# A change to a kernel

A Trainium2 kernel in raw Bass. Each change is traced through the code before it is run; then its result is given, and at the end why.

## The inputs

From the reference program:

~~~python
D_MODEL = 1024
BATCH = 1
SEQ = 512
DEPTH = 2
GLA_HEADS = 4
GLA_DK = 64
GLA_DV = 128
GLA_GATE_RANK = 16
GLA_GATE_TEMP = 16.0
GLA_CHUNK = 64
NSA_HEADS = 8
NSA_KV_GROUPS = 2
NSA_HPG = NSA_HEADS // NSA_KV_GROUPS
NSA_DH = 64
NSA_CMP_BLOCK = 32
NSA_CMP_STRIDE = 16
NSA_CMP_HIDDEN = 128
NSA_SEL_BLOCK = 64
NSA_TOPN = 16
NSA_WINDOW = 512
NSA_QBLOCK = 128
NSA_BRANCHES = 3
SGU_WIDTH = 2 * D_MODEL
SGU_GROUPS = 8
SGU_CHUNK = 128
FFN_HIDDEN = 4 * D_MODEL
NORM_EPS = 1e-6
NEG_BIG = -1e30
POS_BIG = 1e30
EVEN_PROJ_SIZES = (GLA_HEADS * GLA_DK, GLA_HEADS * GLA_DK, GLA_HEADS * GLA_DV, GLA_GATE_RANK, GLA_HEADS * GLA_DV, NSA_HEADS * NSA_DH, NSA_KV_GROUPS * NSA_DH, NSA_KV_GROUPS * NSA_DH, NSA_KV_GROUPS * NSA_DH, NSA_KV_GROUPS * NSA_DH, NSA_KV_GROUPS * NSA_DH, NSA_KV_GROUPS * NSA_DH, NSA_HEADS * NSA_BRANCHES)
EVEN_PROJ_WIDTH = sum(EVEN_PROJ_SIZES)
EVEN_MIX_WIDTH = GLA_HEADS * GLA_DV + NSA_HEADS * NSA_DH
DEPTH_2 = 1
GRID_W = 64
HEAD_DIM = 64
def setup_inputs(seed=0):
    out = dict(first_inputs(seed))
    for name, value in second_inputs(seed + 1).items():
        if name != "x":
            out[name + "_2"] = value
    return out
def setup_inputs(seed=0):
    import zlib
    import numpy as np
    out = dict(_drawn_inputs(seed))
    spreads = {}
    factors = {'nsa_gate_b': 4.689,
     'o_ln_g': 3.8,
     'o_ln_b': 22.564,
     'ln0_b_2': 2.8,
     'b_in_2': 8.0,
     'na_rpb_2': 42.814,
     'swa_sink_2': 64.0,
     'b_out_2': 3.355,
     'ln1_b_2': 2.782,
     'b_ff1_2': 6.871,
     'b_ff2_2': 3.332,
     'ln2_b_2': 2.795}
    for name, (base, spread) in spreads.items():
        noise = np.random.default_rng([zlib.crc32(name.encode()), seed]).standard_normal(out[name].shape)
        drawn = base * np.exp(spread * noise) if base else spread * noise
        out[name] = jnp.asarray(drawn.astype(out[name].dtype))
    for name, factor in factors.items():
        out[name] = (out[name] * factor).astype(out[name].dtype)
    return out
~~~

## The kernel

This version passes the check below. Parts that the changes do not touch are left out, as marked.

~~~python
from contextlib import ExitStack
import numpy as np
import concourse.bass as bass
from concourse import mybir
F32 = mybir.dt.float32
F32R = mybir.dt.float32r
BF16 = mybir.dt.bfloat16
ACT = mybir.ActivationFunctionType
ALU = mybir.AluOpType
AX = mybir.AxisListType
P = 128
T = 512
HT = T // 2
TB = T // P
D = 1024
KC = D // P
# ... lines 17 to 20 left out
HD = 64
# ... lines 22 to 31 left out
BASE, NP = {}, 0
# ... lines 33 to 35 left out
VEC, NV = {}, 0
# ... lines 37 to 39 left out
    VEC[_name] = NV
    NV += _n
CON, NC = {}, 0
# ... lines 43 to 63 left out
        _lo, _hi = max(0, _t - 1) * P, min(TB, _t + 2) * P
        PAIRS.append(("swa", _p, _t, _lo, _hi - _lo))
NU = len(PAIRS)
LAST_OF = {}
for _i, _u in enumerate(PAIRS):
# ... lines 69 to 74 stand in the diff
            i = n - first
            if name.startswith("ffn"):
                return "act" if i % 16 < 8 else "dve"
            if name == "sgu_in":
                return "gelu" if i < 16 else "dve"
# ... lines 80 to 83 left out
READS = {"act": [0], "dve": [0]}
for _n in range(NP):
    _r = panel_reader(_n)
    for _e in READS:
        READS[_e].append(READS[_e][-1] + (_r == _e))
NA_PAIRS = U_SWA - U_NA
BESIDE = set(range(BASE["mix2_in"] + 12, BASE["mix2_branch"]))
QUAD = (2, 3, 4, 5)
LED = ("ffn0", "ffn1", "mix2_in", "ffn2")
TAIL_AT = {"ffn0": 4, "sgu_out": 6, "ffn1": 7, "mix2_out": 9, "ffn2": 11}
NSA_FIRST, NSA_THEN = (7, 6, 4, 5), (2, 3, 0, 1)
BANK = []
# ... lines 96 to 130 left out
def build(nc, stream, x, vec, con, rope, cmp_pos, cmp_w1, cmp_w2, gate_w, w_s, b_s, rpb, mask, out, stop=None):
    with ExitStack() as ctx:
        sems = {}
        def sem(name):
            if name not in sems:
                sems[name] = ctx.enter_context(nc.semaphore(name))
            return sems[name]
# ... lines 138 to 153 left out
        spare = keep("spare", [P, T])
        rs = keep("rs", [P, T])
# ... lines 156 to 158 left out
        vecs = keep("vecs", [P, NV])
# ... lines 160 to 163 left out
        stat = keep("stat", [P, 16, 16])
# ... lines 165 to 167 left out
        def at(name, shape, kb, dt=F32):
            assert shared + int(kb * 1024) + int(np.prod(shape[1:])) * 4 <= nc.sbuf_usable_end, name
            return nc.alloc_sbuf_tensor_at(name, shape, dt, offset=shared + int(kb * 1024))
        xb = at("xb", [P, KC, 2, T], 0, F32R)
        acc = at("acc", [P, KC, T], 32)
# ... lines 173 to 178 stand in the diff
        g_v = at("g_v", [P, TB, T], 32)
        g_s = at("g_s", [P, 2 * TB, 2, P], 40)
        g_q = at("g_q", [P, 2, T], 48)
        g_k = at("g_k", [P, 2, T], 52)
# ... lines 183 to 228 left out
        ps = [ctx.enter_context(nc.psum_tensor(f"ps{i}", [P, T], F32)) for i in range(8)]
        ident = cons[:, CON["ident"]:CON["ident"] + P]
        mean_w = cons[:, CON["mean"]:CON["mean"] + P]
        def col(table, i=0):
            return vecs[:, VEC[table] + i:VEC[table] + i + 1]
        def con_col(name):
            return cons[:, CON[name]:CON[name] + 1]
# ... lines 236 to 238 left out
        taken = {"act": sem("act_taken"), "dve": sem("dve_taken")}
        setup = sem("setup")
        def act_split(act, n, more=0, panels_more=0):
# ... lines 242 to 247 left out
            nc.scalar.activation(ring[:, m % RING, 0], raw[:, m % RING], ACT.Copy).then_inc(hi_done, 1)
        def dve_split(dve, n, more=0):
# ... lines 250 to 253 left out
            nc.vector.tensor_tensor(ring[:, m % RING, 1], raw[:, m % RING], ring[:, m % RING, 0].bitcast(F32),
                                    ALU.subtract).then_inc(lo_done, 1)
        def pe_free_bank(pe, bank, n, more=0):
            before = [m for m in range(max(0, n - 64), n) if bank in BANKS[m]]
            if before and panel_reader(before[-1]) != "gelu":
                r = panel_reader(before[-1])
                pe.wait_ge(taken[r], READS[r][before[-1] + 1] + more)
# ... lines 261 to 263 left out
        def pe_panel(pe, n, operand, ready=None, more=0, free_more=0, blocks=range(KC), bank=None, free=True,
# ... lines 265 to 268 left out
            bank = ps[BANK[n]] if bank is None else bank
            blocks = list(blocks)
            for i, k in enumerate(blocks):
                if ready is not None:
                    pe.wait_ge(ready[0], ready[1] + k + 1)
# ... lines 274 to 286 left out
        def act_item(act, i, dst, src):
            act.wait_ge(sem("xf_ready"), i + 1)
            nc.scalar.activation(dst[:, 0], src, ACT.Copy).then_inc(sem("xhi_ready"), 1)
        def pool_item(pool, i, dst, src):
            pool.wait_ge(sem("xhi_ready"), i + 1)
            nc.gpsimd.tensor_tensor(dst[:, 1], src, dst[:, 0].bitcast(F32), ALU.subtract).then_inc(sem("xlo_ready"), 1)
# ... lines 293 to 297 left out
        def half(s):
            return slice(HT * s, HT * s + HT)
        def act_square(act, i, k, src):
            if 8 * i + k >= 2:
                act.wait_ge(sem("sq_summed"), 8 * i + k - 1)
            nc.scalar.activation(sq[:, k % 2], src, ACT.Square).then_inc(sem("sq_ready"), 1)
        def pool_squares(pool, i):
            for k in range(1, KC - 1):
                pool.wait_ge(sem("sq_ready"), 8 * i + k + 1)
                pool.wait_ge(sem("sq_summed"), 8 * i + (k if k > 1 else 0))
                nc.gpsimd.tensor_tensor(part[:, :], sq[:, 0] if k == 1 else part[:, :], sq[:, k % 2], ALU.add)\
                    .then_inc(sem("sq_summed"), 2 if k == 1 else 1)
        def pe_squares(pe, i):
            pe.wait_ge(sem("sq_summed"), 8 * i + 7)
            nc.tensor.matmul(ps[7][:, :], mean_w, part[:, :], start=True, stop=False)
            pe.wait_ge(sem("sq_ready"), 8 * i + 8)
            nc.tensor.matmul(ps[7][:, :], mean_w, sq[:, 1], start=False, stop=True).then_inc(sem("sq_summed"), 1)
        STEPS = ([("rs", 0), ("step", 0), ("out", 0), ("step", 1), ("split", 0), ("step", 2), ("out", 1), ("step", 3),
                  ("out", 2), ("out", 3), ("split", 1), ("step", 4), ("step", 5), ("split", 2), ("step", 6), ("split", 3),
                  ("step", 7), ("last", 0)],
                 [("rs", 1)] + [("step", k) for k in range(7)] + [("split", 4), ("step", 7), ("last", 1), ("split", 5),
# ... lines 319 to 325 stand in the diff
                    n, bank = n0 + q, q // 2 + (0 if s else 4)
                    if s == 0:
# ... lines 328 to 334 stand in the diff
                                                  stop=(k == KC - 1 and w == 1))
                    if s == 1:
                        mm.then_inc(panel_done, 1)
                    elif q % 2 == 1:
                        mm.then_inc(sem("tail_a"), 1)
                    after(s, q)
        def pe_hold(pe, bank, count):
            for _ in range(count):
                nc.tensor.matmul(bank[:, :], ident, cons[:, CON["scan"]:CON["scan"] + HT], start=True, stop=True)
        HOLD = {"ffn0": (0, 3), "ffn1": (0, 3), "mix2_in": (7, 9), "ffn2": (3, 3)}
        def pe_quad(pe, name, ready, after):
            n0 = BASE[name]
            for s in range(2):
                for k in range(KC):
                    if s == 0 and k % 2 == 0:
                        pe.wait_ge(lo_done, n0 + k // 2 + 1)
                    if k == 0:
                        if s == 0:
                            pe_free(pe, n0 + 1)
                        pe_hold(pe, ps[QUAD[1]][:, half(s)], HOLD[name][s])
                    pe.wait_ge(*ready(s, k))
                    for c in range(4):
                        if s == 0 and k == 0:
                            pe_free(pe, n0 + c)
# ... lines 359 to 373 left out
        def tail_out(eng, name, s, p):
            n0, t0 = tail_base(name)
            if s == 0:
                eng.wait_ge(sem("tail_out"), t0 + p + 1)
            else:
                eng.wait_ge(taken["dve"], READS["dve"][n0 + 2 * p + 2])
        def dve_tail(dve, name, s, p, dst):
            n0, t0 = tail_base(name)
            if s == 0:
                dve.wait_ge(sem("tail_a"), t0 + p + 1)
            else:
                dve.wait_ge(panel_done, n0 + 2 * p + 2)
            src = ps[p if s else 4 + p][:, :].rearrange("p (c t) -> p c t", c=2)
            two = dst[:, 4 + 2 * p:6 + 2 * p, half(s)]
            ins = nc.vector.tensor_tensor(two, two, src, ALU.add)
            if s == 0:
                ins.then_inc(sem("tail_out"), 1)
            else:
                ins.then_inc(taken["dve"], 2)
        def act_post_full(act, r, k):
            nc.scalar.activation(xf[:, k], acc[:, k], ACT.Square).then_inc(sem("post_sq"), 1)
        def act_post_square(act, r, name, s, p):
# ... lines 396 to 398 left out
            nc.scalar.activation(xf[:, 2 * p:2 * p + 2, half(s)], acc[:, 4 + 2 * p:6 + 2 * p, half(s)], ACT.Square)\
                .then_inc(sem("post_sq"), 1)
        def pool_post_full(pool, r):
            pool.wait_ge(sem("base_ready"), 1 if r == 1 else 2)
            for k in range(4):
                pool.wait_ge(sem("post_sq"), 8 * r + k + 1)
                if k > 0:
                    pool.wait_ge(sem("post_part"), POST_PART[r] + k)
                nc.gpsimd.tensor_tensor(part[:, :], part[:, :], xf[:, k], ALU.add).then_inc(sem("post_part"), 1)
        def pool_post_half(pool, r, s, q):
            pool.wait_ge(sem("post_sq"), 8 * r + 4 + 2 * s + q // 2 + 1)
# ... lines 410 to 412 left out
        def pe_post(pe, r, s):
            if r == 0:
                pe.wait_ge(sem("post_part"), 5 * s + 5)
                nc.tensor.matmul(ps[6 + s][:, half(s)], mean_w, part[:, half(s)], start=True, stop=False)
                pe.wait_ge(sem("post_sq"), 4 * s + 4)
                nc.tensor.matmul(ps[6 + s][:, half(s)], mean_w, xf[:, 3, 0:HT], start=False, stop=False)
                mm = nc.tensor.matmul(ps[6 + s][:, half(s)], mean_w, xf[:, 3, HT:T], start=False, stop=True)
            else:
                pe.wait_ge(sem("post_part"), POST_PART[r] + (5 + s + 1 if r == 2 else 4 + 3 * s + 3))
                nc.tensor.matmul(ps[6 + s][:, half(s)], mean_w, part[:, half(s)], start=True, stop=False)
                pe.wait_ge(sem("post_sq"), 8 * r + (6 + s + 1 if r == 2 else 4 + 2 * s + 2))
                mm = nc.tensor.matmul(ps[6 + s][:, half(s)], mean_w, xf[:, 3, half(s)], start=False, stop=True)
            mm.then_inc(sem("post_summed"), 1)
        def act_post_sd(act, r, s):
            act.wait_ge(sem("post_summed"), 2 * r + s + 1)
            nc.scalar.activation(ps[6 + s][:, half(s)], ps[6 + s][:, half(s)], ACT.Sqrt,
                                 bias=con_col("eps6") if r in (0, 2) else 0.0).then_inc(sem("post_sd"), 1)
        def dve_post_rs(dve, chain, r, s):
            dve.wait_ge(sem("post_sd"), 2 * r + s + 1)
            chain(nc.vector.reciprocal(ps[6 + s][:, half(s)], ps[6 + s][:, half(s)]))
        def dve_post_scale(dve, r, s, k, g):
            nc.vector.scalar_tensor_tensor(out=acc[:, k, half(s)], in0=acc[:, k, half(s)], scalar=col("norm_g", g * KC + k),
                                           in1=ps[6 + s][:, half(s)], op0=ALU.mult, op1=ALU.mult).then_inc(sem("post_ready"), 1)
        def dve_post_add(dve, r, s, k):
            dve.wait_ge(sem("post_ready"), 16 * r + 8 * s + k + 1)
            nc.vector.tensor_tensor(h[:, k, half(s)], h[:, k, half(s)], acc[:, k, half(s)], ALU.add)\
                .then_inc(sem("h_ready"), 1)
# ... lines 440 to 464 left out
        def act_boundary(act, r, name, g_pre, square):
            def hi(s, k):
                act.wait_ge(sem("h_ready"), 16 * r + 8 * s + k + 1)
# ... lines 468 to 497 left out
        def pre_ready(name):
            return lambda s, k: (sem("pre_lo"), PRE_AT[name] + 8 * s + k + 1)
        def dve_pre_lo(dve, g, k):
            dve.wait_ge(sem("pre_hi"), k + 1)
            nc.vector.scalar_tensor_tensor(out=xa[:, k, 1], in0=h[:, k], scalar=col("norm_g", g * KC + k),
                                           in1=xa[:, k, 0].bitcast(F32), op0=ALU.mult, op1=ALU.subtract)\
# ... lines 504 to 508 left out
        def pe_pair(pe, n, ready):
# ... lines 510 to 512 left out
            for k in range(KC):
                pe.wait_ge(ready[0], ready[1] + k + 1)
# ... lines 515 to 529 left out
        def pool_mean_full(pool, m, src, ready):
            for k in range(1, 4):
                pool.wait_ge(*ready(k))
                if k > 1:
                    pool.wait_ge(sem("mean_part"), MEAN_PART[m] + k - 1)
                nc.gpsimd.tensor_tensor(part[:, :], src[:, 0] if k == 1 else part[:, :], src[:, k], ALU.add)\
                    .then_inc(sem("mean_part"), 1)
        def pe_mean(pe, m, s, src, ready):
            if m > 0:
                pe.wait_ge(sem("mean_part"), MEAN_PART[m] + 3)
                nc.tensor.matmul(ps[2 - 2 * s][:, half(s)], mean_w, part[:, half(s)], start=True, stop=False)
            for k in range(0 if m == 0 else 4, KC):
                pe.wait_ge(*ready(k))
                mm = nc.tensor.matmul(ps[2 - 2 * s][:, half(s)], mean_w, src[:, k, half(s)], start=(m == 0 and k == 0),
                                      stop=k == KC - 1)
            mm.then_inc(sem("mean_summed"), 1)
        def dve_centre(dve, m, s, k, src):
            if k == 0:
# ... lines 548 to 566 stand in the diff
            chain(nc.vector.reciprocal(ps[6 + s][:, half(s)], ps[6 + s][:, half(s)]))
        def dve_norm(dve, m, s, k, g):
            nc.vector.scalar_tensor_tensor(out=h[:, k, half(s)], in0=h[:, k, half(s)], scalar=col(g, k), in1=ps[6 + s][:, half(s)],
                                           op0=ALU.mult, op1=ALU.mult).then_inc(sem("normed"), 1)
        def act_ln_out(act, m, s, k, b):
            act.wait_ge(sem("normed"), 16 * m + 8 * s + k + 1)
            nc.scalar.activation(xa[:, k, 0, half(s)], h[:, k, half(s)], ACT.Identity, bias=col(b, k))\
                .then_inc(sem("ln_hi"), 1)
            act.wait_ge(sem("ln_hi"), 16 * m + 8 * s + k + 1)
            nc.scalar.activation(h[:, k, half(s)], h[:, k, half(s)], ACT.Identity, bias=col(b, k)).then_inc(sem("ln_h"), 1)
        def pool_ln_lo(pool, m, s, k):
            pool.wait_ge(sem("ln_h"), 16 * m + 8 * s + k + 1)
            nc.gpsimd.tensor_tensor(xa[:, k, 1, half(s)], h[:, k, half(s)], xa[:, k, 0, half(s)].bitcast(F32),
                                    ALU.subtract).then_inc(sem("ln_lo"), 1)
# ... lines 581 to 587 stand in the diff
            for j in range(4, 2 * KC):
                pe_panel(pe, base + j, xa if j < KC else xb, (sem("ff_lo"), u0) if j == KC else None)
            def turn(g):
                for j in range(2 * KC):
                    n = base + j
                    if j < 4:
                        pe.wait_ge(taken["dve"], READS["dve"][base] + KC * (g - 1) + 4 + j + 1)
                    else:
                        r = panel_reader(n - 4)
                        pe.wait_ge(taken[r], READS[r][n - 3] + KC * g)
                    pe_panel(pe, n, xa if j < KC else xb,
                             (sem("ff_lo"), u0 + KC * g) if j == KC else None, more=2 * KC * g, free=False,
                             bank=ps[j % 4])
            with pe.Fori(1, 3) as g:
                turn(g)
# ... lines 603 to 610 stand in the diff
            def panel(g, j):
                if j >= 1 and j <= KC:
                    act.wait_ge(sem("ff_sq"), u0 + j + KC * g)
                    nc.scalar.activation(xb[:, j - 1, 0], ffsq[:, (j - 1) % 2], ACT.Copy).then_inc(sem("ff_hi"), 1)
                if j < KC:
# ... lines 616 to 619 left out
                    b = 0.0 if bias is None else vecs[:, bass.ds(VEC[bias] + j + KC * g, 1)]
                    at = QUAD[j] if g is first and j < 4 else j % 4
                    nc.scalar.activation(relu[:, j % 2], ps[at][:, :], ACT.Relu, bias=b).then_inc(taken["act"], 1)
            first = 0
            for j in range(2 * KC):
# ... lines 625 to 627 left out
                if s == "ffn2" and j < KC:
                    nc.scalar.activation(acc[:, j], h[:, j], ACT.Identity, scale=ALPHA, bias=col("b_ff2", j))\
                        .then_inc(sem("acc_begun"), 1)
                if squares is not None and j >= KC:
                    act_square(act, squares, j - KC, h[:, j - KC])
# ... lines 633 to 636 left out
            for j in range(2 * KC - 4):
                act_split(act, base + 6 * KC + j)
                if squares is not None and j == 2:
                    act.wait_ge(sem("sq_summed"), 8 * squares + KC)
                    nc.scalar.activation(part[:, :], ps[7][:, :], ACT.Square, scale=ROOT8, bias=con_col("eps8"))\
                        .then_inc(sem("base_ready"), 1)
# ... lines 643 to 648 left out
        def post_full(act, s, r, k):
            n = tail_base(s)[0] - 4 + k
            act.wait_ge(taken["dve"], READS["dve"][n + 1])
            act_post_full(act, r, k)
        def dve_ffn(dve, s):
            base = BASE[s]
            u0 = 4 * KC * FFNS.index(s)
            def square(g, j):
                dve.wait_ge(taken["act"], READS["act"][base] + j + 1 + KC * g)
# ... lines 658 to 660 left out
                nc.vector.tensor_tensor(xb[:, j, 1], ffsq[:, j % 2], xb[:, j, 0].bitcast(F32),
                                        ALU.subtract).then_inc(sem("ff_lo"), 1)
            def gather(g, j):
# ... lines 664 to 668 left out
                else:
                    if g is first:
                        dve.wait_ge(sem("acc_begun"), k + 1)
                    else:
                        dve.wait_ge(taken["dve"], READS["dve"][base] + k + 1 + KC * (g - 1))
                    ins = nc.vector.tensor_tensor(acc[:, k], acc[:, k], src, ALU.add)
# ... lines 675 to 689 left out
                        gather(g, j)
            for j in range(2 * KC - 4):
                dve_split(dve, base + 6 * KC + j)
                if j < KC:
# ... lines 694 to 699 stand in the diff
            kind, p, t, k0, nk = PAIRS[i]
            if i >= 1:
                pe.wait_ge(sem("at_max" if PAIRS[i - 1][0] == "na" else "at_probs"), 2 * i)
            q = {"na": a_q, "swa": w_q}.get(kind, n_q)
# ... lines 704 to 781 left out
        def act_attention(act, first, last, buffers, early, beside, out):
            probs, turned = buffers
            for i in range(first, last + 2):
                if i < last:
                    kind, p, t, k0, nk = PAIRS[i]
                    for g in range(2):
# ... lines 788 to 792 left out
                        nc.scalar.activation(probs[:, i % 2, g, 0:nk], src, ACT.Exp, bias=stat[:, NMAX, s:s + 1],
                                             accum_out=stat[:, SUM, s:s + 1]).then_inc(sem("at_probs"), 1)
# ... lines 795 to 872 left out
        def dve_outs(dve, name, count, scale=None):
            for k in range(4):
# ... lines 875 to 877 left out
                bank = ps[4 + (count + k) % 2][:, :]
# ... lines 879 to 889 left out
        def act_value(act, n, bias=0.0):
# ... lines 891 to 914 left out
        def _(sp):
            sp.dma_start(cons[:, :], con).then_inc(setup, 16)
            sp.dma_start(vecs[:, :], vec).then_inc(setup, 16)
# ... lines 918 to 939 left out
        def _(pool):
# ... lines 941 to 968 left out
            for s in range(2):
                for q in range(3):
                    for c in range(2):
                        if q == 0 and c == 0:
                            continue
                        pool.wait_ge(sem("post_sq"), 4 * s + q + 1)
                        if 2 * q + c > 1:
                            pool.wait_ge(sem("post_part"), 5 * s + 2 * q + c - 1)
                        nc.gpsimd.tensor_tensor(part[:, half(s)], xf[:, 0, 0:HT] if 2 * q + c == 1 else part[:, half(s)],
                                                xf[:, q, half(c)], ALU.add).then_inc(sem("post_part"), 1)
# ... lines 979 to 983 left out
            pool.wait_ge(sem("h_ready"), 4 * KC)
# ... lines 985 to 989 left out
            for k in range(2 * KC):
                pool.wait_ge(sem("xhi_ready"), ITEM["sgu"] + k + 1)
                nc.gpsimd.tensor_tensor(ylo[:, k].rearrange("p (t d) -> p t d", t=TB),
                                        u[:, k].rearrange("p (t d) -> p t d", t=TB),
                                        yhi[:, :, k * P:(k + 1) * P].bitcast(F32), ALU.subtract)\
                    .then_inc(sem("xlo_ready"), 1)
            for k in range(1, 6):
                pool.wait_ge(sem("post_sq"), 16 + k + 1)
                if k > 1:
                    pool.wait_ge(sem("post_part"), POST_PART[2] + k - 1)
                nc.gpsimd.tensor_tensor(part[:, :], xf[:, 0] if k == 1 else part[:, :], xf[:, k % 4], ALU.add)\
                    .then_inc(sem("post_part"), 1)
            for s in range(2):
                pool.wait_ge(sem("post_sq"), 16 + 6 + s + 1)
                pool.wait_ge(sem("post_part"), POST_PART[2] + 5 + s)
# ... lines 1005 to 1010 stand in the diff
            for q in range(3):
                pool_post_half(pool, 3, 1, q)
            pool.wait_ge(panel_done, BASE["ffn1"] + 64)
            pool.dma_start(ropes[:, :, :], rope).then_inc(sem("rope_in"), 16)
# ... lines 1015 to 1022 left out
            def mask_rpb(hd):
                pool.wait_ge(sem(f"rpb_in{hd % 4}"), 16 * (hd // 4 + 1))
                v = t2[:, hd % 4].rearrange("p (s c) -> p s c", c=NA_W)
                m = cons[:, CON["nacol"]:CON["nacol"] + NA_W].unsqueeze(1).to_broadcast([P, 14, NA_W])
                nc.gpsimd.tensor_tensor(v, v, m, ALU.add).then_inc(sem("rpb_masked"), 1)
# ... lines 1028 to 1038 left out
            def pool_ln(m, name, src, lo):
                n0 = tail_base(name)[0]
# ... lines 1041 to 1048 left out
        def _(pe):
# ... lines 1050 to 1082 left out
            def gla_outputs(first):
# ... lines 1084 to 1087 left out
                for t in (first, first + 1):
                    for odd in range(2):
                        bank = ps[(6 if t % 2 else 4) + odd]
# ... lines 1091 to 1096 left out
                for t in (first, first + 1):
                    for p in range(2):
                        for odd in range(2):
                            bank = ps[(6 if t % 2 else 4) + odd]
# ... lines 1101 to 1240 left out
            for s in range(2):
                for j in range(4):
# ... lines 1243 to 1247 left out
                    bank = ps[NSA_THEN[j] if s else NSA_FIRST[j]]
# ... lines 1249 to 1258 left out
            def sums(r):
                def tail(s, q):
                    if s == 1 and q == 0:
                        pe_post(pe, r, 0)
                def quad(s, k):
                    if s == 0 and k == 2:
                        pe_post(pe, r, 1)
                return tail, quad
# ... lines 1267 to 1279 left out
            for s in range(2):
                for k in range(KC):
                    if s == 0 and k % 2 == 0:
                        pe.wait_ge(lo_done, B + k // 2 + 1)
                    if s == 0 and k == 0:
                        pe.wait_ge(taken["dve"], READS["dve"][B - 4])
                    if s == 1 and k == 0:
                        pe_hold(pe, ps[V_BANKS[0][2]][:, half(0)], 4)
                    pe.wait_ge(*pre_ready("sgu_in")(s, k))
                    v_blocks(0, k, (2 * s, 2 * s + 1))
                    sums(1)[1](s, k)
            for g in range(1, 4):
                if g == 1:
                    pe.wait_ge(taken["dve"], READS["dve"][B])
# ... lines 1294 to 1350 left out
            for s in range(2):
                pe_free_bank(pe, 0 if s else 4, O + 12)
                for q in range(4):
# ... lines 1354 to 1361 left out
                                                  stop=(i == 1 and k == KC - 1 and w == 1))
                    if s == 1:
                        mm.then_inc(panel_done, 1)
                        if q == 0:
# ... lines 1366 to 1378 stand in the diff
                n = M2 + i
                pe_panel(pe, n, xa)
                if n - 1 in VT:
                    pe_value(pe, n - 1)
# ... lines 1383 to 1386 left out
            def beside_na(i):
# ... lines 1388 to 1391 left out
                for c in range(6):
# ... lines 1393 to 1398 left out
                    pe.wait_ge(taken["act"], READS["act"][M2 + 13 + c])
# ... lines 1400 to 1410 left out
            for c in range(KC):
                n = BASE["mix2_branch"] + c
                pe_panel(pe, n, xb, (sem("o_lo"), 0) if c == 0 else None, blocks=range(4), last=False)
                if c >= 2:
                    pe.wait_ge(sem("branch_taken"), c - 1)
                pe_panel(pe, n, xb, (sem("o_lo"), 0) if c == 0 else None, blocks=range(4, 8), free=False,
                         bank=ps[6 + c % 2])
            for k in range(4):
                pe_panel(pe, BASE["mix2_out"] + k, xs, item_ready("mixed") if k == 0 else None)
            def pe_ln(m, name, src):
                n0, t0 = tail_base(name)
                def tail(s, q):
                    if s == 1 and q == 0:
                        pe_mean(pe, m, 0, src, lambda k: (sem("tail_out"), t0 + k // 2 - 1))
# ... lines 1425 to 1432 left out
            tail, quad = pe_ln(1, "mix2_out", h)
# ... lines 1434 to 1438 left out
        def _(act):
# ... lines 1440 to 1448 left out
            nc.scalar.activation(ps[7][:, :], ps[7][:, :], ACT.Sqrt, bias=con_col("eps6")).then_inc(sem("pre_sd"), 1)
# ... lines 1450 to 1456 left out
            def gla_logs():
                for p in range(2):
                    chain(nc.scalar.activation(g_t[:, p], g_t[:, p], ACT.Exp, scale=-1.0))
                for p in range(2):
                    nc.scalar.activation(g_t[:, p], g_t[:, p], ACT.Ln, bias=con_col("one")).then_inc(sem("gla_ln"), 1)
# ... lines 1462 to 1481 left out
            def gla_out(t):
                for odd in range(2):
                    bank = ps[(6 if t % 2 else 4) + odd]
# ... lines 1485 to 1488 left out
            for i in range(21):
                n = M0 + i
                act_split(act, n)
                if i == 0:
                    act.wait_ge(taken["dve"], 1)
                    nc.scalar.activation(misc[32:64, :], misc[32:64, :], ACT.Sigmoid,
                                         bias=vecs[32:64, VEC["nsa_gate_b"]:VEC["nsa_gate_b"] + 1])\
# ... lines 1496 to 1515 left out
                if i == 19:
                    act.wait_ge(sem("gla_ssq"), TB)
                    nc.scalar.activation(stat[:, 1, 0:16], stat[:, 0, 0:16], ACT.Sqrt, scale=1.0 / P,
                                         bias=con_col("eps6")).then_inc(sem("gla_sd"), 1)
# ... lines 1520 to 1563 left out
            def square_nsa(s, q):
                if s == 0:
                    act.wait_ge(sem("tail_out"), q + 1)
                else:
                    act.wait_ge(taken["dve"], READS["dve"][BASE["mix0_nsa"] + q + 1])
                if s == 1:
                    if q < 3:
                        act.wait_ge(sem("post_part"), max(1, 2 * q + 1))
                    else:
                        act.wait_ge(sem("post_summed"), 1)
                nc.scalar.activation(xf[:, q].rearrange("p (c t) -> p c t", c=2), acc[:, 2 * q:2 * q + 2, half(s)], ACT.Square)\
                    .then_inc(sem("post_sq"), 1)
# ... lines 1576 to 1591 left out
            def v_copy(t):
                v_sums(0, t)
                nc.scalar.activation(v_tok[:, t, 0:T], ps[V_BANKS[0][t]][:, :], ACT.Copy).then_inc(sem("v_copied"), 1)
            def pre_square(k):
                if k >= 4:
                    act.wait_ge(sem("pre_part"), max(1, k - 4))
                nc.scalar.activation(xf[:, k % 4], h[:, k], ACT.Square).then_inc(sem("pre_sq"), 1)
# ... lines 1599 to 1608 left out
            nc.scalar.activation(ps[2][:, :], ps[2][:, :], ACT.Sqrt, bias=con_col("eps6")).then_inc(sem("pre_sd"), 1)
# ... lines 1610 to 1614 left out
            for t in range(TB):
                nc.scalar.activation(v_tok[:, t, 0:T], v_tok[:, t, 0:T], ACT.Gelu_apprx_tanh,
                                     scale=stat[:, 15, TB + t:TB + t + 1]).then_inc(sem("v_gelu"), 1)
            for g in range(1, 4):
# ... lines 1619 to 1622 left out
                for t in range(TB):
                    v_sums(g, t)
                    nc.scalar.activation(v_tok[:, t, g * T:(g + 1) * T], ps[V_BANKS[g][t]][:, :], ACT.Gelu_apprx_tanh,
                                         scale=stat[:, 15, TB + t:TB + t + 1]).then_inc(sem("v_gelu"), 1)
                act_split(act, B + 4 * g + 4)
            for i in range(2 * KC):
# ... lines 1629 to 1631 left out
                act.wait_ge(taken["dve"], READS["dve"][n + 1])
                nc.scalar.activation(u[:, i], u[:, i], ACT.Gelu_apprx_tanh).then_inc(sem("u_gelu"), 1)
                if i == 1:
                    act.wait_ge(sem("wsum_ready"), 1)
                    for c in range(2):
                        ins = nc.scalar.activation(wsum[:, 4 * c:4 * c + 4].rearrange("p g d -> p (g d)"), ps[4 + c][:, :],
                                                   ACT.Copy, scale=float(D))
                    ins.then_inc(sem("wsum_out"), 1)
                    act.wait_ge(sem("vn_var"), TB)
                    nc.scalar.activation(stat[:, 1, 0:TB], stat[:, 0, 0:2 * TB:2], ACT.Sqrt, bias=con_col("eps6"))\
# ... lines 1642 to 1647 left out
            def square_out(s, q):
                if q == 3:
                    if s == 0:
                        act.wait_ge(sem("tail_out"), TAIL_AT["sgu_out"] + 1)
                        act.wait_ge(sem("post_part"), POST_PART[2] + 3)
                    else:
                        act.wait_ge(taken["dve"], READS["dve"][B + 16])
                    nc.scalar.activation(xf[:, 2:4, half(s)], acc[:, 6:8, half(s)], ACT.Square).then_inc(sem("post_sq"), 1)
            for j in range(13):
                act_split(act, B + j)
                if j >= 2 and j % 2 == 0:
                    k = j // 2 - 1
                    act.wait_ge(taken["dve"], READS["dve"][B + j])
                    if k >= 4:
# ... lines 1662 to 1680 stand in the diff
                    split_to("mix2_in", 1 + (0, 2, 5).index(k))
            for k in range(KC):
                act_var_square(act, 0, 1, k, lnsq)
            act_var_sd(act, 0, 1)
            for k in range(KC):
                act_ln_out(act, 0, 1, k, "ln0_b")
            for q in (4, 5, 6):
                split_to("mix2_in", q)
            for i in range(12):
# ... lines 1690 to 1692 left out
                b = col("b_in", i)
                if i < 4:
                    quad_out(act, "mix2_in", i)
                    nc.scalar.activation(a_q[:, i], ps[BANK[n]][:, :], ACT.Identity, bias=bqa[:, i:i + 1],
                                         scale=HD ** -0.5).then_inc(taken["act"], 1)
                elif i < 8:
                    copy_out(n, a_k[:, i - 4], ACT.Identity, bias=b)
# ... lines 1700 to 1721 left out
            def sigmoid(j):
                act.wait_ge(taken["act"], READS["act"][BASE["mix2_gate"] + j + 1])
# ... lines 1724 to 1764 left out
        def _(dve):
# ... lines 1766 to 2017 left out
            dve.wait_ge(taken["act"], READS["act"][BASE["mix0_nsa"]])
# ... lines 2019 to 2032 left out
            nc.vector.reciprocal(stat[:, 15, TB:2 * TB], stat[:, 15, 0:TB]).then_inc(sem("v_rs"), 1)
# ... lines 2034 to 2046 left out
            def mix_bias(k):
# ... lines 2048 to 2050 left out
                nc.vector.scalar_tensor_tensor(out=bmix[:, k], in0=wsum[:, k // 2], scalar=col("sgu_b", k), in1=bs[:, k // 2],
                                               op0=ALU.mult, op1=ALU.add).then_inc(sem("bmix"), 1)
            def v_normalise(t):
                nc.vector.tensor_scalar(v_tok[:, t], v_tok[:, t], stat[:, 5, 2 * t:2 * t + 1], stat[:, 2, t:t + 1],
                                        ALU.subtract, ALU.mult).then_inc(sem("v_normed"), 1)
            def mix_out(k):
                dve.wait_ge(sem("mixed_v"), k + 1)
                dve.wait_ge(sem("bmix"), k + 1)
                bias = bmix[:, k].unsqueeze(1).to_broadcast([P, TB, P])
# ... lines 2060 to 2065 left out
                nc.vector.tensor_tensor(u[:, k], u[:, k], sq[:, k % 2], ALU.mult).then_inc(sem("xf_ready"), 1)
            for i in range(2 * KC):
# ... lines 2068 to 2071 left out
                nc.vector.tensor_tensor(u[:, i], ps[BANK[n]][:, :], rs[:, :], ALU.mult).then_inc(taken["dve"], 1)
# ... lines 2073 to 2092 left out
            def out_sgu(s, q):
                if q == 3:
# ... lines 2095 to 2099 left out
                    ins = nc.vector.tensor_copy(acc[:, 6:8, half(s)], src)
                    if s == 0:
                        ins.then_inc(sem("tail_out"), 1)
                    else:
                        ins.then_inc(taken["dve"], 4)
            for j in range(13):
                dve_split(dve, B + j)
                if j % 2 == 1:
                    dve.wait_ge(panel_done, B + j + 1)
                    nc.vector.tensor_copy(acc[:, j // 2], ps[BANK[B + j]][:, :]).then_inc(taken["dve"], 2)
            dve_boundary(dve, chain, 2, 5, "ffn1", 6, out_sgu)
# ... lines 2111 to 2144 stand in the diff
            for q in (4, 5, 6):
                split_to("mix2_in", q)
            def rope_out(c):
                dve.wait_ge(sem("rope_turn"), c + 1)
                s = HD ** -0.5 if c < 4 else 1.0
                nc.vector.scalar_tensor_tensor(out=rtmp2[0][:, :], in0=rtmp[:, c % 2], scalar=s, in1=ropes[:, 0],
                                               op0=ALU.mult, op1=ALU.mult)
                chain(nc.vector.scalar_tensor_tensor(out=rtmp2[1][:, :], in0=ps[3][:, :], scalar=s,
                                                     in1=ropes[:, 1], op0=ALU.mult, op1=ALU.mult))
                dst = w_q[:, c] if c < 4 else w_k[:, 0]
                nc.vector.tensor_tensor(dst, rtmp2[0][:, :], rtmp2[1][:, :], ALU.add).then_inc(sem("rope_out"), 1)
# ... lines 2156 to 2200 left out
            for k in range(4):
                dve_split(dve, B + k)
                dve.wait_ge(panel_done, B + k + 1)
                nc.vector.tensor_tensor(h[:, k], h[:, k], ps[BANK[B + k]][:, :], ALU.add).then_inc(taken["dve"], 1)
# ... lines 2205 to 2235 left out
def packed(inputs):
# ... lines 2237 to 2302 left out
        for half in (0, ROPE_HALF):
# ... lines 2304 to 2313 left out
    def stacked(m):
        return np.tile(m.reshape(2, HD, P).transpose(1, 0, 2).reshape(HD, 2 * P), (2, 1))
# ... lines 2316 to 2337 left out
~~~

## The check

Each version is built for the chip and then run in the instruction-level simulator with its race detector on. The run must end, and the outputs must be finite and agree with the reference within bounds. A version can fail by a data race, a semaphore race, a deadlock, NaN or inf, wrong values, a read of memory that it has not written, or a refusal by the build. The simulator fills memory that was never written with NaN and refuses most reads of bytes that still belong to an earlier tile. The race detector takes semaphore waits and drains, with what follows from them, as order. Queue order serves between TensorE's matmuls and transposes, except in the row-tile case below; on another engine it does not order a compute instruction's write after an earlier compute instruction's read, whatever the distance. It also counts as data races, when nothing orders them, two engines on one PSUM bank and 32-partition quadrant, reads included; two matmuls from different row tiles of one tiling mode into one bank and quadrant; and two Pool instructions in which different Q7 cores both read or both write the same 16 partitions, the cores being counted from each operand's start partition. A wait on an engine's compute instruction covers its earlier compute instructions. Most reads of SBUF or PSUM bytes last written under another tensor's name are refused, padding included.

## Change 1, to the kernel above

~~~diff
--- before.py
+++ after.py
@@ -69,6 +69,8 @@
     LAST_OF[("nsa" if _u[0] in ("sel", "win") else _u[0], _u[1])] = _i
 ENDS = {_i: _n for _n, _i in LAST_OF.items()}
 ROOT8 = float(np.sqrt(8e-6))
+ROOT8_LN = float(np.sqrt(8e-5))
+GAIN = 14
 def panel_reader(n):
     for name, first, count in [(s, BASE[s], c) for s, c in STAGES]:
         if first <= n < first + count:
@@ -173,6 +175,7 @@
         relu = at("relu", [P, 2, T], 48)
         ffsq = at("ffsq", [P, 2, T], 52)
         lnsq = at("lnsq", [P, KC, HT], 48)
+        lneps = at("lneps", [P, T], 56)
         xfh = nc.alloc_sbuf_tensor_at("xfh", [P, KC, HT], F32, offset=xf_at)
         g_at = at("g_at", [P, 4, TB, P], 0)
         g_ke = at("g_ke", [P, 2, TB, 2, P], 8)
@@ -319,7 +322,7 @@
                                                                   ("split", 6)])
         def tail_base(name):
             return BASE[name] + dict(STAGES)[name] - 4, TAIL_AT[name]
-        def pe_tail(pe, name, operand, after):
+        def pe_tail(pe, name, operand, after, inside=lambda s, q, k: None):
             n0, _ = tail_base(name)
             for s in range(2):
                 for q in range(4):
@@ -328,7 +331,10 @@
                         pe.wait_ge(lo_done, n + 1)
                     if q % 2 == 0:
                         pe_free_bank(pe, bank, n0)
+                    if name == "ffn1" and bank == 5:
+                        pe.wait_ge(sem("base_centred"), KC)
                     for k in range(KC):
+                        inside(s, q, k)
                         for w, xx in ((0, 0), (0, 1), (1, 0)):
                             mm = nc.tensor.matmul(ps[bank][:, half(q % 2)], ring[:, n % RING, w, k * P:(k + 1) * P],
                                                   operand[:, k, xx, half(s)], start=(k == 0 and w == 0 and xx == 0),
@@ -548,19 +554,79 @@
                 dve.wait_ge(sem("mean_summed"), 2 * m + s + 1)
             nc.vector.tensor_tensor(h[:, k, half(s)], src[:, k, half(s)], ps[2 - 2 * s][:, half(s)], ALU.subtract)\
                 .then_inc(sem("centred"), 1)
+        def pool_base_sum(pool):
+            pool.wait_ge(sem("h_ready"), 48)
+            for k in range(1, KC):
+                if k > 1:
+                    pool.wait_ge(sem("base_sum"), k - 1)
+                nc.gpsimd.tensor_tensor(spare[:, :], h[:, 0] if k == 1 else spare[:, :], h[:, k], ALU.add)\
+                    .then_inc(sem("base_sum"), 1)
+        def pe_base_mean(pe):
+            pe.wait_ge(sem("base_sum"), KC - 1)
+            nc.tensor.matmul(ps[5][:, :], mean_w, spare[:, :], start=True, stop=True).then_inc(sem("base_mean"), 1)
+        def dve_base_centre(dve, k):
+            dve.wait_ge(sem("base_mean"), 1)
+            dve.wait_ge(sem("sq_ready"), 8 * 2 + KC)
+            nc.vector.tensor_tensor(h[:, k], h[:, k], ps[5][:, :], ALU.subtract).then_inc(sem("base_centred"), 1)
+        def acc_final(s, k):
+            n0, t0 = tail_base("ffn1")
+            if k < 4:
+                return taken["dve"], READS["dve"][n0 - 4 + k + 1]
+            if s == 0:
+                return sem("tail_out"), t0 + k // 2 - 1
+            return taken["dve"], READS["dve"][n0 + 2 * (k // 2) - 2]
+        def pe_gain_mean(pe, s, blocks):
+            for k in blocks:
+                pe.wait_ge(*acc_final(s, k))
+                if k == 0:
+                    pe.wait_ge(sem("gain"), 1)
+                    if s == 1:
+                        pe.wait_ge(*acc_final(1, 4))
+                mm = nc.tensor.matmul(ps[2 - 2 * s][:, half(s)], stat[:, GAIN, k:k + 1].to_broadcast([P, P]),
+                                      acc[:, k, half(s)], start=k == 0, stop=k == KC - 1)
+                if k == KC - 1:
+                    mm.then_inc(sem("mean_summed"), 1)
+        def act_scale_sd(act, s):
+            act.wait_ge(sem("post_summed"), 2 * 3 + s + 1)
+            nc.scalar.activation(rs[:, half(s)], ps[6 + s][:, half(s)], ACT.Sqrt).then_inc(sem("post_sd"), 1)
+            act.wait_ge(sem("post_sd"), 2 * 3 + s + 1)
+            nc.scalar.activation(lneps[:, half(s)], rs[:, half(s)], ACT.Square, scale=ROOT8_LN).then_inc(sem("eps_sq"), 1)
+        def dve_gain(dve, s, k):
+            if k == 0:
+                dve.wait_ge(sem("mean_summed"), s + 1)
+            dve.wait_ge(sem("post_sq"), 8 * 3 + (k + 1 if k < 4 else 4 + 2 * s + k // 2 - 1))
+            nc.vector.scalar_tensor_tensor(out=acc[:, k, half(s)], in0=acc[:, k, half(s)], scalar=col("norm_g", 7 * KC + k),
+                                           in1=ps[2 - 2 * s][:, half(s)], op0=ALU.mult, op1=ALU.subtract)\
+                .then_inc(sem("gained"), 1)
+        def dve_base_scale(dve, s, k):
+            if k == 0:
+                dve.wait_ge(sem("post_sd"), 2 * 3 + s + 1)
+                dve.wait_ge(sem("base_centred"), KC)
+            nc.vector.tensor_tensor(h[:, k, half(s)], h[:, k, half(s)], rs[:, half(s)], ALU.mult)\
+                .then_inc(sem("base_scaled"), 1)
+        def dve_join(dve, s, k):
+            dve.wait_ge(sem("base_scaled"), 8 * s + k + 1)
+            dve.wait_ge(sem("gained"), 8 * s + k + 1)
+            nc.vector.tensor_tensor(h[:, k, half(s)], h[:, k, half(s)], acc[:, k, half(s)], ALU.add)\
+                .then_inc(sem("centred"), 1)
         def act_var_square(act, m, s, k, squares):
             act.wait_ge(sem("centred"), 16 * m + 8 * s + k + 1)
             if s == 1 and k == 0:
                 act.wait_ge(sem("var_summed"), 2 * m + 1)
             nc.scalar.activation(squares[:, k], h[:, k, half(s)], ACT.Square).then_inc(sem("var_sq"), 1)
         def pe_var(pe, m, s, squares):
+            if m == 0:
+                pe.wait_ge(sem("eps_sq"), s + 1)
+                nc.tensor.matmul(ps[6 + s][:, half(s)], mean_w, lneps[:, half(s)], start=True, stop=False)
             for k in range(KC):
                 pe.wait_ge(sem("var_sq"), 16 * m + 8 * s + k + 1)
-                mm = nc.tensor.matmul(ps[6 + s][:, half(s)], mean_w, squares[:, k], start=k == 0, stop=k == KC - 1)
+                mm = nc.tensor.matmul(ps[6 + s][:, half(s)], mean_w, squares[:, k], start=k == 0 and m > 0,
+                                      stop=k == KC - 1)
             mm.then_inc(sem("var_summed"), 1)
         def act_var_sd(act, m, s):
             act.wait_ge(sem("var_summed"), 2 * m + s + 1)
-            nc.scalar.activation(ps[6 + s][:, half(s)], ps[6 + s][:, half(s)], ACT.Sqrt, bias=con_col("eps5"))\
+            nc.scalar.activation(ps[6 + s][:, half(s)], ps[6 + s][:, half(s)], ACT.Sqrt,
+                                 bias=con_col("eps5") if m > 0 else 0.0)\
                 .then_inc(sem("var_sd"), 1)
         def dve_var_rs(dve, chain, m, s):
             dve.wait_ge(sem("var_sd"), 2 * m + s + 1)
@@ -581,7 +647,7 @@
         def ln_ready(m):
             return lambda s, k: (sem("ln_lo"), 16 * m + 8 * s + k + 1)
         FFNS = ("ffn0", "ffn1", "ffn2")
-        def pe_ffn(pe, s, ready, after, squares=None, tail=None):
+        def pe_ffn(pe, s, ready, after, squares=None, tail=None, inside=lambda s, q, k: None):
             base = BASE[s]
             u0 = 4 * KC * FFNS.index(s)
             pe_quad(pe, s, ready, after)
@@ -603,8 +669,10 @@
             for j in range(2 * KC - 4):
                 if j == 1 and squares is not None:
                     pe_squares(pe, squares)
+                    if s == "ffn1":
+                        pe_base_mean(pe)
                 pe_panel(pe, base + 6 * KC + j, xa if j < KC else xb, (sem("ff_lo"), u0 + 3 * KC) if j == KC else None)
-            pe_tail(pe, s, xb, tail)
+            pe_tail(pe, s, xb, tail, inside)
         def act_ffn(act, s, bias=None, r=None, squares=None):
             base = BASE[s]
             u0 = 4 * KC * FFNS.index(s)
@@ -694,6 +762,8 @@
                     square(last, j)
                 else:
                     gather(last, j)
+                if s == "ffn1" and 2 <= j < 2 + KC:
+                    dve_base_centre(dve, j - 2)
             dve_split(dve, base + 7 * KC + 4)
         rows = (slice(0, HD), slice(HD, P))
         def pe_scores(pe, i):
@@ -1005,6 +1075,7 @@
                 nc.gpsimd.tensor_tensor(part[:, half(s)], part[:, half(s)], xf[:, 2, half(s)], ALU.add)\
                     .then_inc(sem("post_part"), 1)
             pool_squares(pool, 2)
+            pool_base_sum(pool)
             pool_post_full(pool, 3)
             for q in range(3):
                 pool_post_half(pool, 3, 0, q)
@@ -1366,13 +1437,20 @@
                             pe_post(pe, 2, 0)
                     elif q == 3:
                         mm.then_inc(sem("tail_a"), 1)
-            pe_ffn(pe, "ffn1", pre_ready("ffn1"), sums(2)[1], 2, sums(3)[0])
-            pe_mean(pe, 0, 0, h, lambda k: (sem("h_ready"), 48 + k + 1))
+            def tail3(s, q):
+                if (s, q) == (0, 3):
+                    pe_gain_mean(pe, 0, range(6))
+                if (s, q) == (1, 0):
+                    pe_post(pe, 3, 0)
+            def inside3(s, q, k):
+                if (s, q, k) == (1, 0, 3):
+                    pe_gain_mean(pe, 0, (6, 7))
+            pe_ffn(pe, "ffn1", pre_ready("ffn1"), sums(2)[1], 2, tail3, inside3)
             pe_var(pe, 0, 0, lnsq)
+            pe_gain_mean(pe, 1, range(KC))
             pe_post(pe, 3, 1)
             def quad0(s, k):
                 if s == 0 and k == 7:
-                    pe_mean(pe, 0, 1, h, lambda i: (sem("h_ready"), 48 + KC + i + 1))
                     pe_var(pe, 0, 1, lnsq)
             pe_quad(pe, "mix2_in", ln_ready(0), quad0)
             for i in range(4, 12):
@@ -1662,19 +1740,21 @@
                         act.wait_ge(sem("post_part"), POST_PART[2] + 1)
                     nc.scalar.activation(xf[:, k % 4], acc[:, k], ACT.Square).then_inc(sem("post_sq"), 1)
             act_boundary(act, 2, "ffn1", 6, square_out)
+            nc.scalar.activation(stat[:, GAIN, 0:KC], vecs[:, VEC["norm_g"] + 7 * KC:VEC["norm_g"] + 8 * KC], ACT.Copy,
+                                 scale=1.0 / D).then_inc(sem("gain"), 1)
             act_ffn(act, "ffn1", r=3, squares=2)
             def split_to(name, q):
                 act_split(act, BASE[name] + q - AHEAD)
             for p in range(2):
                 act_post_square(act, 3, "ffn1", 0, p)
-            act_post_sd(act, 3, 0)
+            act_scale_sd(act, 0)
+            for k in range(KC):
+                act_var_square(act, 0, 0, k, lnsq)
             for p in range(2):
                 act_post_square(act, 3, "ffn1", 1, p)
+            act_var_sd(act, 0, 0)
             split_to("mix2_in", 0)
-            for k in range(KC):
-                act_var_square(act, 0, 0, k, lnsq)
-            act_var_sd(act, 0, 0)
-            act_post_sd(act, 3, 1)
+            act_scale_sd(act, 1)
             for k in range(KC):
                 act_ln_out(act, 0, 0, k, "ln0_b")
                 if k in (0, 2, 5):
@@ -2111,34 +2191,29 @@
             dve_ffn(dve, "ffn1")
             def split_to(name, q):
                 dve_split(dve, BASE[name] + q - AHEAD)
-            def post3(s, k):
-                dve_post_scale(dve, 3, s, k, 7)
-                if k >= 1:
-                    dve_post_add(dve, 3, s, k - 1)
-                if k == KC - 1:
-                    dve_post_add(dve, 3, s, k)
+            def rejoin(s):
+                for k in range(KC):
+                    dve_base_scale(dve, s, k)
+                    if k > 0:
+                        dve_join(dve, s, k - 1)
+                dve_join(dve, s, KC - 1)
             for p in range(2):
                 dve_tail(dve, "ffn1", 0, p, acc)
-            dve_post_rs(dve, chain, 3, 0)
             for k in range(KC):
-                post3(0, k)
-                if k in (3, 7):
-                    dve_tail(dve, "ffn1", 1, k // 4, acc)
+                dve_gain(dve, 0, k)
+            rejoin(0)
+            for p in range(2):
+                dve_tail(dve, "ffn1", 1, p, acc)
+            dve_var_rs(dve, chain, 0, 0)
+            dve_norm(dve, 0, 0, 0, "ln0_g")
+            split_to("mix2_in", 0)
+            for k in range(1, KC):
+                dve_norm(dve, 0, 0, k, "ln0_g")
+                if k in (3, 5, 7):
+                    split_to("mix2_in", (k - 1) // 2)
             for k in range(KC):
-                dve_centre(dve, 0, 0, k, h)
-            split_to("mix2_in", 0)
-            dve_var_rs(dve, chain, 0, 0)
-            for k in range(KC):
-                dve_norm(dve, 0, 0, k, "ln0_g")
-            dve_post_rs(dve, chain, 3, 1)
-            post3(1, 0)
-            post3(1, 1)
-            for k in range(2, KC):
-                post3(1, k)
-                if k in (2, 4, 6):
-                    split_to("mix2_in", k // 2)
-            for k in range(KC):
-                dve_centre(dve, 0, 1, k, h)
+                dve_gain(dve, 1, k)
+            rejoin(1)
             dve_var_rs(dve, chain, 0, 1)
             for k in range(KC):
                 dve_norm(dve, 0, 1, k, "ln0_g")
~~~

### Trace

**Step 1. The hunks in order.**
- Constants `ROOT8_LN` and `GAIN = 14` (a row of `stat`).
- `lneps`, 2 KiB at 56 KiB of the shared area.
- `pe_tail` gains `inside`, and a `base_centred` wait before bank 5 in ffn1.
- New helpers: `pool_base_sum` (`h` to `spare`), `pe_base_mean` (bank 5), `dve_base_centre`, `acc_final`, `pe_gain_mean` (banks 2 and 0), `act_scale_sd` (`rs`, `lneps`), `dve_gain`, `dve_base_scale`, `dve_join`.
- `pe_var` and `act_var_sd` take epsilon from `lneps` for m = 0.
- `pe_ffn` calls `pe_base_mean` at j = 1 of the last group.
- `dve_ffn` centres at j = 2..9.
- Pool adds `pool_base_sum`.
- PE, ACT and DVE ends of ffn1 are reordered. `h_ready` and `post_ready` increments of r = 3 and both m = 0 `pe_mean` calls go.

**Step 2. Is the algebra right?** Before, h + g·acc/sd was centred. Now `dve_base_scale` gives sd·(h − mean h), `dve_gain` gives g·acc − mean(g·acc), and `dve_join` adds them. This is sd times the old centred value. Its variance is sd² times the old one, so epsilon must be 1e-5·sd². `lneps` = 8e-5·sd², and `mean_w` summed over 128 partitions of weight 1/1024 gives 1/8, hence 1e-5·sd². The gain operand carries `scale=1.0 / D`, summed over all 8 blocks. The values agree.

**Step 3. Base sum and base mean.** Pool waits `h_ready` 48, all the increments of r = 0..2. Trips k = 1, 2, 7: h0+h1 to `spare`; wait 1, add h2; wait 6, add h7, count 7. PE waits `KC - 1` = 7. Can Pool be held by PE here? `pool_squares(2)` needs only `sq_ready` and `sq_summed` counts up to 22, so it ends before `pe_squares` is needed. No cycle. Any other users of `spare` would be in left-out lines.

**Step 4. Bank 5 in the last group.** Later ffn panels use `j % 4`, banks 0..3; squares use bank 7. Bank 5 was last a `QUAD` bank in group 0, read by ACT's relu, and PE's later `ff_lo` waits follow that read. DVE reads bank 5 eight times; the tail's first bank-5 write is s = 0, q = 2, behind `pe.wait_ge(sem("base_centred"), KC)`. DVE's waits at j = 2 need PE only at j = 1. No conflict and no cycle.

**Step 5. Does centring overwrite `h` under a reader?** Pool's reads are covered through `base_sum` and `base_mean`. ACT's squares are covered by `sq_ready` 24. DVE's own boundary reads fed `xa`, which PE consumed before `base_mean`. Ordered.

**Step 6. Gain mean, s = 0.** It runs after tail (0, 3) into bank 2. Suspicion: at k = 0 it waits only for gather 0, while panel j = 10 in bank 2 is read by gather 2. The tail at q = 3 waits `lo_done` n+1 for the last ffn1 panel. `split_to` subtracts `AHEAD` to split panel q itself, and starts with q = 0 of `mix2_in` after `dve_split(dve, base + 7 * KC + 4)`, so that last call splits panel base+63. It is issued after gathers 8..11. The check says that a wait on an engine's compute instruction covers its earlier compute instructions, so bank 2 is free.
The group stays open until (1, 0, 3); between, PE writes banks 0 and 4..5 only. The Trainium skill's PSUM page says that a starting matmul clears bits only in its own bank, so the k = 6, 7 matmuls accumulate properly.

**Step 7. `acc_final` counts.** n0 = base+60, t0 = 7. k = 0: gather of panel base+56. k = 4: `tail_out` 8; k = 6: 9, matching the two tail increments. s = 1: k = 4 gives `READS[n0+2]`, k = 6 `READS[n0+4]`; each `dve_tail` adds 2. Panels 60..63 have 60 % 16 = 12, so DVE reads them. All right.

**Step 8. Gain mean, s = 1.** Bank 0 held tail panels. At k = 0 it also waits `acc_final(1, 4)`, which is `dve_tail(1, 0)` draining bank 0. Its reader `dve_gain(1)` precedes `ln_lo` of half 1, which the quad awaits before later panels can reach bank 0.

**Step 9. `dve_gain` over readers of `acc`.** PE's reads end with `mean_summed` s+1. ACT's: k = 3 waits 28; k = 4 s = 0 waits 29; k = 7 s = 0 waits 30; s = 1 gives 31 and 32. Four full and four half squares give 24+8 = 32. The same waits order DVE's earlier tail writes. `dve_join` waits for both of its own inputs.

**Step 10. Banks 6 and 7, `rs`, `lnsq`.** `pe_var` restarts ps[6+s] only after `eps_sq` s+1, which follows `post_sd` and thus ACT's read. The `lneps` matmul opens the group and k = 0 has `start` false. `rs` is written after `post_summed` 7, long after its sgu reads. `lnsq` half 1 keeps its `var_summed` wait. The prior holder of 56..58 KiB is in left-out lines; relu, ffsq and lnsq end at 56.

**Step 11. Deadlock at the join.**
- PE: tail s0, gain 0..5, tail (1, 0) with gain 6, 7, `pe_post(3, 0)`, rest of tail, `pe_var(0, 0)`, gain s1, `pe_post(3, 1)`, quad.
- DVE: tails s0, gain, rejoin 0, tails s1, `dve_var_rs`, norms with splits, gain s1, rejoin 1.
- ACT: squares s0, scale 0, variance squares, squares s1, `act_var_sd`, split 0, scale 1, ln outputs.

`rejoin(0)` needs `pe_post(3, 0)`, issued before anything waiting on DVE's s1 tails. Of DVE's steps, `pe_var(0, 0)` needs `rejoin(0)` only. ACT's s1 squares need the tails, which precede `dve_var_rs`. Scale 1 needs gain s1 on PE, which needs those tails. DVE splits 1, 2, 3 after norms 3, 5, 7 need ACT splits after ln outputs 0, 2, 5, whose norms are already issued. `pe_var(0, 1)` at quad k = 7 needs ln outputs of half 0, then `rejoin(1)`. It drains.

**Step 12. Operands and removed increments.** `stat[:, GAIN, k:k+1].to_broadcast([P, P])` is an fp32 SBUF stationary operand with dim 0 stepping partitions and a zero free step; the Trainium skill names no rule against it. Pool touches SBUF only. DVE takes one PSUM tensor input per instruction. `stat` row 14 is written before use and awaited by `gain`; any other users of the row are not printed. Visible `h_ready` waits stop at 48, and `post_ready` has no visible wait left for r = 3. `mean_summed` and `centred` keep their totals of 2 and 16.

**Step 13. Weighing.** No printed line shows a fault. The riskiest new access is the early bank-2 write of `pe_gain_mean`, closed by `pe.wait_ge(lo_done, n + 1)` at q = 3. The remaining risk lies in unseen uses of `spare`, `stat` row 14 and the bytes at 56 KiB. The forecast is a pass.

Verdict before the run: it passes the check (chance of passing: 80 in 100).

### Result

The version passed the check. It also gave the right result on a Trainium2 chip.

## Why change 1 passed

A near version failed with a data race:

~~~text
PsumBankConflict: PSUM bank conflict (core 0): DVE READ(ps6) and the earlier PE WRITE(ps6) both use PSUM bank 6, partitions 0-31, and nothing orders them: the earlier instruction is PE instruction #6422 and engine DVE is only synchronized with PE instructions through #6405.
Prior Instruction I-7173 :  PE Matmult wait:S[post_sq]>=30 out=[dt.float32@ps6_set:[[512, 128], [1, 256]]] in=[dt.float32@xf_53_set+1536:[[2048, 128], [1, 256]], dt.float32@cons_60_set+128:[[1220, 128], [1, 128]]] start_tensor_calc=False stop_tensor_calc=True tile_size=(128, 128) tile_position=(0, 0)  update:S[post_summed]++1
[cut]
~~~

From that version to this one:

~~~diff
--- before.py
+++ after.py
@@ -581,6 +581,7 @@
                 if k == 0:
                     pe.wait_ge(sem("gain"), 1)
-                    pe.wait_ge(sem("base_ready"), 2)
-                mm = nc.tensor.matmul(ps[6 + s][:, half(1 - s)], stat[:, GAIN, k:k + 1].to_broadcast([P, P]),
+                    if s == 1:
+                        pe.wait_ge(*acc_final(1, 4))
+                mm = nc.tensor.matmul(ps[2 - 2 * s][:, half(s)], stat[:, GAIN, k:k + 1].to_broadcast([P, P]),
                                       acc[:, k, half(s)], start=k == 0, stop=k == KC - 1)
                 if k == KC - 1:
@@ -596,5 +597,5 @@
             dve.wait_ge(sem("post_sq"), 8 * 3 + (k + 1 if k < 4 else 4 + 2 * s + k // 2 - 1))
             nc.vector.scalar_tensor_tensor(out=acc[:, k, half(s)], in0=acc[:, k, half(s)], scalar=col("norm_g", 7 * KC + k),
-                                           in1=ps[6 + s][:, half(1 - s)], op0=ALU.mult, op1=ALU.subtract)\
+                                           in1=ps[2 - 2 * s][:, half(s)], op0=ALU.mult, op1=ALU.subtract)\
                 .then_inc(sem("gained"), 1)
         def dve_base_scale(dve, s, k):
@@ -1442,8 +1443,4 @@
                 if (s, q) == (1, 0):
                     pe_post(pe, 3, 0)
-                if (s, q) == (1, 1):
-                    pe_gain_mean(pe, 1, range(4))
-                if (s, q) == (1, 3):
-                    pe_gain_mean(pe, 1, (4, 5))
             def inside3(s, q, k):
                 if (s, q, k) == (1, 0, 3):
@@ -1451,5 +1448,5 @@
             pe_ffn(pe, "ffn1", pre_ready("ffn1"), sums(2)[1], 2, tail3, inside3)
             pe_var(pe, 0, 0, lnsq)
-            pe_gain_mean(pe, 1, (6, 7))
+            pe_gain_mean(pe, 1, range(KC))
             pe_post(pe, 3, 1)
             def quad0(s, k):
~~~

The place most easily broken is where the gain mean sits while DVE reads it. `dve_gain` waits for `mean_summed` s+1 from PE and for `post_sq` from ACT. PE goes on through the rest of that tail panel to `pe_post(pe, 3, 0)`, which writes `ps[6][:, half(0)]` with no wait on DVE's gain reads.

The near version kept the mean in `ps[6 + s][:, half(1 - s)]`: other columns, same bank and quadrants. Its message fits. After the k = 7 gain matmul come 5 × 3 = 15 tail matmuls for k = 3..7, then two from `pe_post`, 17 in all, and 6422 - 6405 = 17. So #6405 is likely the `mean_summed` matmul, and the DVE read is likely `dve_gain(dve, 0, k)`.

This version puts the mean in `ps[2 - 2 * s][:, half(s)]` and reads it there. Bank 6 is then read by ACT in `act_scale_sd`, after `post_summed`, and bank 2 gets no PE write before the `mix2_in` quad, whose first data wait is `ln_ready(0)`, behind DVE's norm and so behind its gain reads. For s = 1, bank 0 holds a tail result, hence `pe.wait_ge(*acc_final(1, 4))`.

The rule is in the message and the PSUM page: bank and quadrant decide, not columns.

The trace in hindsight. The forecast was right. Steps 6, 8 and 10 decided it: when banks 2 and 0 are free, and how bank 6 passes from `pe_post` to ACT to `pe_var`. Step 6 is false in "PE writes banks 0 and 4..5 only": between the gain 0..5 matmuls, issued after (0, 3), and (1, 0, 3), PE writes bank 0 alone. It also never tested bank 2's next writer, the `mix2_in` quad, against DVE's reads. The other counts recomputed, 28 to 32 for `post_sq` and 8 and 9 for `tail_out` among them, hold. Steps 3, 10 and 12 left `spare`, the bytes at 56 KiB and `stat` row 14 to unseen lines; the pass settles these for the checker, and the correct chip run agrees.

To carry over. When a partial result moves into an unused half of a PSUM bank, list what the producing engine next writes anywhere in that bank and quadrant, and find the wait that holds it until the other engine's last read.
